# Start-up section of the block: partial page loads, adaLN column sums moved partly to TensorE, and the q and k projections in half-page order

A Trainium2 kernel in raw Bass, reviewed for correctness before it was run.

## The reference

~~~python
import jax, jax.numpy as jnp
from jax import lax
import numpy as np
D_MODEL = 1024
BATCH = 1
SEQ = 256
DEPTH = 1
CHUNK = 64
N_LEFT_CHUNKS = 8
BAND = (N_LEFT_CHUNKS + 1) * CHUNK
ATT_HEADS = 8
HEAD_DIM = 64
ATT_WIDTH = ATT_HEADS * HEAD_DIM
MAX_REL = 128
SGU_BLOCK = 128
SGU_GROUPS = 8
SGU_WIDTH = 512
SGU_GROUP_DIM = SGU_WIDTH // SGU_GROUPS
IN_WIDTH = 3 * ATT_WIDTH + 2 * SGU_WIDTH
N_BRANCHES = 2
N_EXPERTS = 32
TOP_K = 4
D_EXPERT = D_MODEL
SWIGLU_LIMIT = 7.0
SWIGLU_ALPHA = 1.702
EXPERT_BLOCK = 256
N_MOD = 6
EPS = 1e-6
kernel_name = "hybrid_chunk_attn_gmlp_moe_block"
def rmsnorm(x, g):
    xf = x.astype(jnp.float32)
    y = xf * lax.rsqrt(jnp.mean(xf * xf, axis=-1, keepdims=True) + EPS)
    return (y * g.astype(jnp.float32)).astype(x.dtype)
def layernorm(x, g, b):
    xf = x.astype(jnp.float32)
    mu = jnp.mean(xf, axis=-1, keepdims=True)
    var = jnp.mean(jnp.square(xf - mu), axis=-1, keepdims=True)
    y = (xf - mu) * lax.rsqrt(var + EPS)
    return (y * g.astype(jnp.float32) + b.astype(jnp.float32)).astype(x.dtype)
def chunk_attention(q, k, v, rel_bias):
    B, S, _ = q.shape
    n_chunks = S // CHUNK
    q = q.reshape(B, n_chunks, CHUNK, ATT_HEADS, HEAD_DIM)
    k = k.reshape(B, n_chunks, CHUNK, ATT_HEADS, HEAD_DIM)
    v = v.reshape(B, n_chunks, CHUNK, ATT_HEADS, HEAD_DIM)
    pad = ((0, 0), (N_LEFT_CHUNKS, 0), (0, 0), (0, 0), (0, 0))
    kp = jnp.pad(k, pad)
    vp = jnp.pad(v, pad)
    kb = jnp.concatenate([kp[:, j:j + n_chunks] for j in range(N_LEFT_CHUNKS + 1)], axis=2)
    vb = jnp.concatenate([vp[:, j:j + n_chunks] for j in range(N_LEFT_CHUNKS + 1)], axis=2)
    scores = jnp.einsum('bcqhd,bckhd->bchqk', q, kb).astype(jnp.float32) * (HEAD_DIM ** -0.5)
    rel = (N_LEFT_CHUNKS * CHUNK + jnp.arange(CHUNK, dtype=jnp.int32)[:, None]) \
        - jnp.arange(BAND, dtype=jnp.int32)[None, :]
    idx = jnp.clip(rel, -MAX_REL, MAX_REL) + MAX_REL
    bias = rel_bias[:, idx].astype(jnp.float32)
    scores = scores + bias[None, None]
    kpos = jnp.arange(n_chunks, dtype=jnp.int32)[:, None] * CHUNK - N_LEFT_CHUNKS * CHUNK \
        + jnp.arange(BAND, dtype=jnp.int32)[None, :]
    valid = (kpos >= 0)[None, :, None, None, :]
    scores = jnp.where(valid, scores, -1e30)
    p = jax.nn.softmax(scores, axis=-1).astype(v.dtype)
    o = jnp.einsum('bchqk,bckhd->bcqhd', p, vb)
    return o.reshape(B, S, ATT_WIDTH)
def spatial_gating(z, ln_g, ln_b, w_s, b_s):
    B, S, _ = z.shape
    z = jax.nn.gelu(z, approximate=False)
    u, vv = jnp.split(z, 2, axis=-1)
    vv = layernorm(vv, ln_g, ln_b)
    n_blocks = S // SGU_BLOCK
    vv = vv.reshape(B, n_blocks, SGU_BLOCK, SGU_GROUPS, SGU_GROUP_DIM)
    causal = jnp.tril(jnp.ones((SGU_BLOCK, SGU_BLOCK), dtype=w_s.dtype))
    wm = w_s * causal[None]
    s = jnp.einsum('gts,bnsgd->bntgd', wm, vv) + b_s.T[None, None, :, :, None]
    return u * s.reshape(B, S, SGU_WIDTH)
def moe_ffn(h, w_router, b_router, w_gate_up, b_gate_up, w_down, b_down):
    B, S, D = h.shape
    xt = h.reshape(-1, D)
    N = xt.shape[0]
    logits = (xt @ w_router + b_router).astype(jnp.float32)
    top_v, top_i = lax.top_k(logits, TOP_K)
    gates = jax.nn.softmax(top_v, axis=-1).astype(h.dtype)
    n_assign = N * TOP_K
    flat_e = top_i.reshape(-1).astype(jnp.int32)
    flat_tok = jnp.arange(n_assign, dtype=jnp.int32) // TOP_K
    flat_g = gates.reshape(-1)
    order = jnp.argsort(flat_e)
    sorted_e = flat_e[order]
    sorted_tok = flat_tok[order]
    sorted_g = flat_g[order]
    counts = jnp.zeros((N_EXPERTS,), jnp.int32).at[flat_e].add(1)
    padded = (counts + EXPERT_BLOCK - 1) // EXPERT_BLOCK * EXPERT_BLOCK
    pad_end = jnp.cumsum(padded)
    pad_start = pad_end - padded
    start = jnp.cumsum(counts) - counts
    rank = jnp.arange(n_assign, dtype=jnp.int32) - start[sorted_e]
    dest = pad_start[sorted_e] + rank
    n_blocks = -(-n_assign // EXPERT_BLOCK) + N_EXPERTS
    P = n_blocks * EXPERT_BLOCK
    buf_tok = jnp.zeros((P,), jnp.int32).at[dest].set(sorted_tok)
    buf_g = jnp.zeros((P,), h.dtype).at[dest].set(sorted_g)
    block_start = jnp.arange(n_blocks, dtype=jnp.int32) * EXPERT_BLOCK
    block_e = jnp.minimum(jnp.searchsorted(pad_end, block_start, side='right'), N_EXPERTS - 1)
    xb = xt[buf_tok].reshape(n_blocks, EXPERT_BLOCK, D)
    def expert_block(args):
        xblk, e = args
        gu = xblk @ w_gate_up[e] + b_gate_up[e]
        x_glu = jnp.minimum(gu[:, :D_EXPERT], SWIGLU_LIMIT)
        x_lin = jnp.clip(gu[:, D_EXPERT:], -SWIGLU_LIMIT, SWIGLU_LIMIT)
        act = x_glu * jax.nn.sigmoid(SWIGLU_ALPHA * x_glu) * (x_lin + 1)
        return act @ w_down[e] + b_down[e]
    yb = lax.map(expert_block, (xb, block_e)).reshape(P, D)
    out = jnp.zeros_like(xt).at[buf_tok].add(yb * buf_g[:, None])
    return out.reshape(B, S, D)
def setup_inputs(seed: int = 0) -> dict:
    key = jax.random.key(seed)
    ks = jax.random.split(key, 26)
    L, D = DEPTH, D_MODEL
    def nrm(k, shape, scale):
        return jax.random.normal(k, shape, jnp.float32) * scale
    return {
        "x": nrm(ks[0], (BATCH, SEQ, D), 1.0),
        "c": nrm(ks[1], (BATCH, D), 1.0),
        "w_ada": nrm(ks[2], (L, D, N_MOD * D), D ** -0.5),
        "b_ada": nrm(ks[3], (L, N_MOD * D), 0.02),
        "g_pre_mix": 1.0 + nrm(ks[4], (L, D), 0.05),
        "g_post_mix": 1.0 + nrm(ks[5], (L, D), 0.05),
        "w_in": nrm(ks[6], (L, D, IN_WIDTH), D ** -0.5),
        "rel_bias": nrm(ks[7], (L, ATT_HEADS, 2 * MAX_REL + 1), 0.5),
        "sgu_ln_g": 1.0 + nrm(ks[8], (L, SGU_WIDTH), 0.05),
        "sgu_ln_b": nrm(ks[9], (L, SGU_WIDTH), 0.02),
        "w_spatial": nrm(ks[10], (L, SGU_GROUPS, SGU_BLOCK, SGU_BLOCK), 0.5 * SGU_BLOCK ** -0.5),
        "b_spatial": 1.0 + nrm(ks[11], (L, SGU_GROUPS, SGU_BLOCK), 0.1),
        "w_branch_a": nrm(ks[12], (L, ATT_WIDTH, D), ATT_WIDTH ** -0.5),
        "w_branch_b": nrm(ks[13], (L, SGU_WIDTH, D), SGU_WIDTH ** -0.5),
        "w_gate": nrm(ks[14], (L, D, N_BRANCHES * D), D ** -0.5),
        "b_gate": nrm(ks[15], (L, N_BRANCHES * D), 0.02),
        "w_out": nrm(ks[16], (L, D, D), D ** -0.5),
        "g_pre_ffn": 1.0 + nrm(ks[17], (L, D), 0.05),
        "g_post_ffn": 1.0 + nrm(ks[18], (L, D), 0.05),
        "w_router": nrm(ks[19], (L, D, N_EXPERTS), D ** -0.5),
        "b_router": nrm(ks[20], (L, N_EXPERTS), 0.01),
        "w_gate_up": nrm(ks[21], (L, N_EXPERTS, D, 2 * D_EXPERT), D ** -0.5),
        "b_gate_up": nrm(ks[22], (L, N_EXPERTS, 2 * D_EXPERT), 0.02),
        "w_down": nrm(ks[23], (L, N_EXPERTS, D_EXPERT, D), D_EXPERT ** -0.5),
        "b_down": nrm(ks[24], (L, N_EXPERTS, D), 0.02),
    }
def reference(x, c, w_ada, b_ada, g_pre_mix, g_post_mix, w_in, rel_bias, sgu_ln_g, sgu_ln_b,
              w_spatial, b_spatial, w_branch_a, w_branch_b, w_gate, b_gate, w_out,
              g_pre_ffn, g_post_ffn, w_router, b_router, w_gate_up, b_gate_up, w_down, b_down):
    c_act = jax.nn.silu(c)
    for l in range(DEPTH):
        mod = (c_act @ w_ada[l] + b_ada[l])[:, None, :]
        sh1, sc1, gt1, sh2, sc2, gt2 = jnp.split(mod, N_MOD, axis=-1)
        h = rmsnorm(x, g_pre_mix[l]) * (1 + sc1) + sh1
        proj = h @ w_in[l]
        q = proj[..., :ATT_WIDTH]
        k = proj[..., ATT_WIDTH:2 * ATT_WIDTH]
        v = proj[..., 2 * ATT_WIDTH:3 * ATT_WIDTH]
        z = proj[..., 3 * ATT_WIDTH:]
        y_a = chunk_attention(q, k, v, rel_bias[l])
        y_b = spatial_gating(z, sgu_ln_g[l], sgu_ln_b[l], w_spatial[l], b_spatial[l])
        gates = jax.nn.sigmoid(h @ w_gate[l] + b_gate[l])
        g_a, g_b = jnp.split(gates, N_BRANCHES, axis=-1)
        merged = g_a * (y_a @ w_branch_a[l]) + g_b * (y_b @ w_branch_b[l])
        y = rmsnorm(merged @ w_out[l], g_post_mix[l])
        x = x + gt1 * y
        h = rmsnorm(x, g_pre_ffn[l]) * (1 + sc2) + sh2
        y = moe_ffn(h, w_router[l], b_router[l], w_gate_up[l], b_gate_up[l], w_down[l], b_down[l])
        y = rmsnorm(y, g_post_ffn[l])
        x = x + gt2 * y
    return x
_drawn_inputs = setup_inputs
def setup_inputs(seed=0):
    import zlib
    import numpy as np
    out = dict(_drawn_inputs(seed))
    spreads = {}
    factors = {'b_gate': 4.127, 'b_gate_up': 6.096, 'b_down': 8.0, 'sgu_ln_g': 3.2, 'sgu_ln_b': 3.494}
    for name, (base, spread) in spreads.items():
        noise = np.random.default_rng([zlib.crc32(name.encode()), seed]).standard_normal(out[name].shape)
        drawn = base * np.exp(spread * noise) if base else spread * noise
        out[name] = __import__('jax').numpy.asarray(drawn.astype(out[name].dtype))
    for name, factor in factors.items():
        out[name] = (out[name] * factor).astype(out[name].dtype)
    return out
~~~

## The kernel before

This version passed the check below.

Parts that the change does not touch are left out, as marked.

~~~python
from contextlib import ExitStack
import concourse.bass as bass
from concourse import mybir
ALU = mybir.AluOpType
ACT = mybir.ActivationFunctionType
F32 = mybir.dt.float32
I32 = mybir.dt.int32
BF16 = mybir.dt.bfloat16
AX = mybir.AxisListType
P = 128
TOK, D = 256, 1024
TT = TOK // P
KD = D // P
AW = 512
KA = AW // P
HEADS, HD = 8, 64
NREL = 257
GROUPS = 8
NMOD = 6
NEXP, TOPK = 32, 4
F = 1024
TB = 64
NARROW = 32
NBLK = TOK // TB
BR = 256
NBR = F // BR
LIMIT, ALPHA, EPS = 7.0, 1.702, 1e-6
NEG = -1e30
TAKEN, FILLER = -3e38, 3e38
RANK, COUNT = 2 * NEXP, 4 * NEXP
BW = 3 * P
PAGE = 4096
PAIR = 2 * P
RING = 5
PAGES = [("dve", "ada", 1, 0), ("dve", "ada", 1, 1), ("pe", "q", 0, 0), ("dve", "ada", 0, 0), ("dve", "ada", 0, 1)]
PAGES += [("pe", "k", 0, 0), ("pe", "v", 0, 0), ("dve", "ada", 2, 0), ("pe", "vv", 0, 0), ("dve", "ada", 2, 1)]
PAGES += [("pe", "u", 0, 0), ("dve", "ada", 3, 0), ("dve", "ada", 3, 1)]
for _n in range(4):
    PAGES += [("pe", "gate", _n, 0), ("dve", "ada", 4 + _n // 2, _n % 2)]
PAGES += [("pe", "ba", 0, 0), ("pe", "bb", 0, 0), ("pe", "wo", 0, 0), ("pe", "wo", 1, 0)]
IN_COL = {"q": 0, "k": AW, "v": 2 * AW, "u": 3 * AW, "vv": 4 * AW}
EARLY = {0: ((0, 2), (2, 4)), 1: ((0, 2), (2, 3), (3, 4)), 3: ((0, 2), (2, 4))}
FIXED = 4
RUN = (NEXP - FIXED) // 4
RUN_RANK = (3 * RUN, 0, 2 * RUN, RUN)
def bias_rows_of(slot, hh):
    return slice(64 * slot + 32 * hh, 64 * slot + 32 * hh + NBR)
def page_of(name, part=0, half=0):
    return [n for n, pg in enumerate(PAGES) if pg[1:] == (name, part, half)][0]
def consumed(n):
    who, name, i, _ = PAGES[n]
    if who == "dve":
        return "dve_page", sum(1 for pg in PAGES[:n + 1] if pg[0] == "dve")
    if name in ("ba", "bb"):
        return "branch", KD
    if name == "wo":
        return "wo", TT + 1
    turns = {"q": 0, "k": 0, "v": 2}.get(name, 3)
    return "proj", 2 * sum(1 for pg in PAGES[:n + 1] if pg[0] == "pe") + turns
def block_program(nc, x, c, w_ada, b_ada, g_pre_mix, g_post_mix, w_in, rel_rev, sgu_ln_g, sgu_ln_b,
                  w_spatial, b_spatial, w_branch_a, w_branch_b, w_gate, b_gate, w_out, g_pre_ffn,
                  g_post_ffn, w_router, b_router, w_gate_up, b_gate_up, w_down, b_down, out):
    with ExitStack() as ctx:
        def sb(name, shape, dt=F32):
            return ctx.enter_context(nc.sbuf_tensor(name, shape, dt))
        def psum(name, shape):
            return ctx.enter_context(nc.psum_tensor(name, shape, F32))
        def sem(name):
            return ctx.enter_context(nc.semaphore(name))
        arena = sb("arena", [P, 11 * PAGE])
        def page(n, cols=PAGE):
            return arena[:, n * PAGE:n * PAGE + cols]
        def part(start, cols):
# ... lines 74 to 171 left out
        top8 = small[:, 208:224].rearrange("p (t e) -> p t e", t=TT)
        untaken = small[:, 224:296].rearrange("p (t e) -> p t e", t=TT)
        r1 = small[:, 344:352]
        wr_shift_sum = small[:, 296:328]
        expert_rank = small[0:NEXP, 136:137]
        UP, TOKS, TURN = (0, 1), 2, 3
        pp = psum("pp", [P, 4, 512])
        po = psum("po", [P, 4, 512])
        bias_rows = nc.dram_tensor("bias_rows", [HEADS, BW], F32)
        gain2_dram = nc.dram_tensor("gain2_dram", [1, D], F32)
        x1_dram = nc.dram_tensor("x1_dram", [P, TT, D], F32)
        s_page = [sem(f"s_page{i}") for i in range(RING)]
        s_dve_page, s_qsplit = sem("s_dve_page"), sem("s_qsplit")
        s_early = {n: [sem(f"s_early{n}_{i}") for i in range(len(cuts) - 1)] for n, cuts in EARLY.items()}
        s_x, s_c, s_ws, s_bm = sem("s_x"), sem("s_c"), sem("s_ws"), sem("s_bm")
        s_modrows, s_colrows, s_colT, s_cols = sem("s_modrows"), sem("s_colrows"), sem("s_colT"), sem("s_cols")
        s_ln, s_bs, s_wr = sem("s_ln"), sem("s_bs"), sem("s_wr")
        s_brow, s_bfill, s_brows, s_bias, s_bmask = (sem("s_brow"), sem("s_bfill"), sem("s_brows"),
                                                     sem("s_bias"), sem("s_bmask"))
        s_gain = [sem(f"s_gain{i}") for i in range(4)]
        s_gspill, s_places, s_gback = sem("s_gspill"), sem("s_places"), sem("s_gback")
        s_qfix, s_qT = sem("s_qfix"), sem("s_qT")
        s_const, s_pool, s_colsum, s_acc = sem("s_const"), sem("s_pool"), sem("s_colsum"), sem("s_acc")
        s_cT, s_csig, s_cact = sem("s_cT"), sem("s_csig"), sem("s_cact")
        s_adasum, s_mod_a, s_mod_v = sem("s_adasum"), sem("s_mod_a"), sem("s_mod_v")
        s_wsm = sem("s_wsm")
        s_ssx, s_xr, s_xhat, s_xT = sem("s_ssx"), sem("s_xr"), sem("s_xhat"), sem("s_xT")
        s_mixcol, s_hTa, s_hTv = sem("s_mixcol"), sem("s_hTa"), sem("s_hTv")
        s_proj, s_projev = sem("s_proj"), sem("s_projev")
        s_mv, s_lnsq, s_lnn, s_lng, s_lnd = sem("s_mv"), sem("s_lnsq"), sem("s_lnn"), sem("s_lng"), sem("s_lnd")
        s_sgu, s_yb = sem("s_sgu"), sem("s_yb")
        s_score, s_soft, s_exp, s_prob = sem("s_score"), sem("s_soft"), sem("s_exp"), sem("s_prob")
        s_pT, s_pTev, s_pv, s_ya = sem("s_pT"), sem("s_pTev"), sem("s_pv"), sem("s_ya")
        s_br, s_mg, s_merged = sem("s_br"), sem("s_mg"), sem("s_merged")
        s_wo0 = sem("s_wo0")
# ... lines 207 to 241 left out
        def page_src(n):
            _, name, i, half = PAGES[n]
            if name == "ada":
                return ada_v[:, 4 * half:4 * half + 4, i * D:(i + 1) * D]
            if name == "gate":
                return gate_v[:, :, i * 512:(i + 1) * 512]
            if name == "wo":
                return wo_v[:, 4 * i:4 * i + 4, :]
            if name in ("ba", "bb"):
                return {"ba": ba_v, "bb": bb_v}[name]
            return in_v[:, :, IN_COL[name]:IN_COL[name] + AW]
        def page_k(n, k):
            cols = D if PAGES[n][1] in ("ada", "wo", "ba", "bb") else AW
            return page(n % RING)[:, k * cols:(k + 1) * cols]
        def page_landed(eng, n):
            eng.wait_ge(s_page[n % RING], 16 * (n // RING + 1))
        def page_free(eng, n):
            signal, count = consumed(n)
            eng.wait_ge({"dve_page": s_dve_page, "branch": s_br, "wo": s_wo, "proj": s_proj}[signal], count)
        def branch_bank(m):
            return pp[:, (m + 1) % 4, :]
        def xT_bank(k):
            return po[:, k // 2, (k % 2) * TOK:(k % 2 + 1) * TOK]
        block = ctx.enter_context(nc.Block())
        @block.sync
        def _(sp):
            def small_loads(n):
                if n == 0:
                    sp.dma_start(c_rows, c.rearrange("a (k p) -> (a k) p", p=P)).then_inc(s_c, 16)
# ... lines 271 to 276 left out
                if n == 10:
                    sp.dma_start(ln_g, sgu_ln_g[0:1, :].to_broadcast([P, AW])).then_inc(s_ln, 16)
                    sp.dma_start(ln_b, sgu_ln_b[0:1, :].to_broadcast([P, AW])).then_inc(s_ln, 16)
                    for r in range(2):
                        sp.dma_start(bsb[HD * r:HD * r + HD, :, :],
                                     bs_v[r:r + 1].to_broadcast([HD, KA, P])).then_inc(s_bs, 16)
                if n == 14:
                    sp.dma_start(scale, g_pre_ffn[0:1, :].to_broadcast([P, D])).then_inc(s_gain[2], 16)
# ... lines 285 to 294 left out
            for n in range(len(PAGES)):
                small_loads(n)
                if n == page_of("gate", 3):
                    sp.wait_ge(s_sgu, KA // 2)
                    load_gu(1, 1, 1)
                if n == page_of("wo", 0):
                    sp.wait_ge(s_zero, 2)
                    for j in range(2):
                        sp.dma_start(y_sb[j * TB:j * TB + NEXP, :],
                                     b_down[0][:, j * 512:(j + 1) * 512]).then_inc(s_bd, 16)
                if n >= RING:
                    page_free(sp, n - RING)
                if n - RING == page_of("q"):
                    sp.wait_ge(s_qfix, 1)
                src = page_src(n)
                if n in EARLY:
                    for (lo, hi), signal in zip(EARLY[n], s_early[n] + [s_page[n]]):
                        sp.dma_start(page(n)[:, lo * D:hi * D].rearrange("p (k n) -> p k n", k=hi - lo),
                                     src[:, lo:hi, :]).then_inc(signal, 16)
                    continue
                if n == page_of("q"):
                    for half, signal in enumerate((s_qsplit, s_page[n])):
                        cols = slice(half * TOK, (half + 1) * TOK)
                        sp.dma_start(page(n).rearrange("p (k n) -> p k n", k=KD)[:, :, cols],
                                     src[:, :, cols]).then_inc(signal, 16)
                    continue
                sp.dma_start(page(n % RING).rearrange("p (k n) -> p k n", k=src.shape[1]),
                             src).then_inc(s_page[n % RING], 16)
            def load_dlo(slot, e):
                sp.dma_start(dlo_w[slot].rearrange("p (g r) d -> p g (r d)", r=2),
                             dn_v[e, :, 0:2, :]).then_inc(s_dlo[slot], 16)
            def load_dhi(e, r):
                sp.dma_start(dhi_w[:, 2 * r:2 * r + 2, :].rearrange("p k d -> p (k d)"),
                             dn_v[e, :, 2 + r, :]).then_inc(s_dhi[r], 16)
            load_bgu(0, 0)
            load_bgu(1, 1)
            page_free(sp, page_of("gate", 3))
            load_gu(0, 0, 0)
            sp.wait_ge(s_pv, KA)
            load_gu(1, 1, 2)
            page_free(sp, page_of("ba"))
            for slot, i in ((0, 1), (0, 2), (1, 3)):
                load_gu(slot, slot, i)
# ... lines 338 to 340 left out
            load_gu(0, 0, 3)
            page_free(sp, page_of("wo", 1))
            load_gu(1, 1, 0)
            sp.wait_ge(s_spill, 16 * TT)
# ... lines 345 to 396 left out
        def _(pool):
            g = nc.gpsimd
            g.memset(ident[:], 0.0).then_inc(s_pool, 1)
            g.memset(ones[:], 1.0).then_inc(s_pool, 1)
            g.memset(eps_col, EPS).then_inc(s_pool, 1)
            pool.wait_ge(s_pool, 3)
            g.affine_select(out=ident[:], in_=ident[:], compare_op=ALU.not_equal, fill=1.0, base=0,
                            pattern=[[-1, P]], channel_multiplier=1).then_inc(s_const, 1)
            g.iota(tabs[:, 2, :], pattern=[[1, NEXP]], base=0, channel_multiplier=0)
            g.affine_select(out=before, in_=ones[:], compare_op=ALU.is_gt, fill=0.0, base=0,
                            pattern=[[1, P]], channel_multiplier=-1).then_inc(s_const, 1)
            g.iota(iota[:], pattern=[[1, TOK]], base=0, channel_multiplier=0,
                   allow_small_or_imprecise_dtypes=True).then_inc(s_const, 1)
            for group in range(4):
                pool.wait_ge(s_const, 3 + group)
                rows = bias_rows_of(group // 2, group % 2)
                g.tensor_copy(pick[rows, :, :], ident[rows, rows].rearrange("r (i a) -> r i a", a=1).to_broadcast(
                    [NBR, NBR, TB])).then_inc(s_const, 1)
            pool.wait_ge(s_brow, 16)
            g.tensor_copy(brow[:, 0:P - 1], brow[:, P - 1:P].to_broadcast([HEADS, P - 1])).then_inc(s_bfill, 1)
# ... lines 417 to 421 left out
            pool.wait_ge(s_brows, 16)
            pool.wait_ge(s_proj, 4)
            window = bass.AP(bias_rows, 0, [[1, P], [BW, HEADS], [1, TOK]])
            pool.dma_start(bias, window).then_inc(s_bias, 16)
# ... lines 426 to 442 left out
            pool.wait_ge(s_gspill, 16)
            g.memset(grids, -1.0).then_inc(s_pool, 1)
            pool.wait_ge(s_pool, 4)
            g.iota(key_add, pattern=[[-1, NEXP]], base=NEXP - 1, channel_multiplier=0,
                   allow_small_or_imprecise_dtypes=True).then_inc(s_pool, 1)
            g.iota(values[:, 2, :], pattern=[[1, NEXP]], base=0, channel_multiplier=0,
                   allow_small_or_imprecise_dtypes=True)
            for j in range(4):
                g.iota(place_rank[:, j:4 * RUN:4], pattern=[[1, RUN]], base=FIXED + RUN_RANK[j],
                       channel_multiplier=0, allow_small_or_imprecise_dtypes=True)
            pool.wait_ge(s_pool, 5)
            for e in range(FIXED):
                ins = g.memset(key_add[:, e:e + 1], 1e4 * (FIXED - e))
            ins.then_inc(s_places, 1)
            for t in range(TT):
                for half in range(2):
# ... lines 459 to 466 left out
        def _(act):
# ... lines 468 to 471 left out
            act.dma_start(mod_rows, b_ada[:, 0:2 * D].rearrange("a (k p) -> (a k) p", p=P)).then_inc(s_modrows, 16)
            act.wait_ge(s_cact, 1)
            a.activation(c_sig, c_col, ACT.Sigmoid).then_inc(s_csig, 1)
            for half in range(2):
# ... lines 476 to 478 left out
            for t in range(TT):
                a.activation(x_squares, x_sb[:, t, :], ACT.Square, accum_out=ssq[:, t:t + 1]).then_inc(s_act, 1)
                act.wait_ge(s_act, t + 1)
            act.wait_ge(s_pool, 3)
            a.activation(rms[:, 0:2], ssq[:, 0:2], ACT.Sqrt, scale=1.0 / D, bias=eps_col).then_inc(s_ssx, 1)
            act.wait_ge(s_xr, 1)
# ... lines 485 to 487 left out
            def evac(dst, func, n_banks=1, **kw):
                nonlocal bank
                act.wait_ge(s_proj, bank + 1)
                a.activation(dst, pp[:, bank % 4, :], func, **kw).then_inc(s_projev, 1)
                bank += 1
            def heads(buf, b):
                return buf[:, 2 * b:2 * b + 2, :].rearrange("p m t -> p (m t)")
            for k in (0, 1, 2, 3, 6, 7):
                act.wait_ge(s_mixcol, 1 if k < KD // 2 else 2)
                a.activation(hT[:, k, :], xT_bank(k), ACT.Copy, scale=mix_scale[:, k:k + 1]).then_inc(s_hTa, 1)
            for b in range(2):
                evac(heads(qT, b), ACT.Copy, scale=float(HD) ** -0.5)
            for k in (0, 1, 2, 3, 6, 7):
                act.wait_ge(s_mixcol, 3 if k < KD // 2 else 4)
                a.activation(hT[:, k, :], xT_bank(k), ACT.Identity, scale=mix_scale[:, k:k + 1],
                             bias=mix_shift[:, k:k + 1]).then_inc(s_hTa, 1)
            for b in range(2):
                evac(heads(kT, b), ACT.Copy)
            for b in range(2):
                evac(wsT[:, 4 * b:4 * b + 4, :].rearrange("p g t -> p (g t)"), ACT.Copy)
            for t in range(TT):
                evac(v_sb[:, t, :], ACT.Copy)
            act.wait_ge(s_proj, bank + 1)
            a.activation(q_col, pp[:, bank % 4, 0:KA], ACT.Copy, scale=float(HD) ** -0.5).then_inc(s_projev, 1)
            bank += 1
            for t in range(TT):
# ... lines 514 to 526 left out
            def evac_gates(n):
                nonlocal bank
                act.wait_ge(s_proj, bank + 1)
                for i in range(2):
                    m = 2 * n + i
                    ins = a.activation(gates[:, m, :], pp[:, bank % 4, i * TOK:(i + 1) * TOK], ACT.Sigmoid,
                                       bias=bg_col[:, m:m + 1])
                ins.then_inc(s_projev, 1)
                bank += 1
            softmax_exp(0)
# ... lines 537 to 549 left out
            for t in range(TT):
                for half in range(2):
                    act.wait_ge(s_wo, 1 if t == 0 else 2 + half)
                    a.activation(squares[half], po[:, 2 * t + half, :], ACT.Square,
                                 scale=float(D) ** -0.5,
# ... lines 555 to 581 left out
            for j in range(2):
                a.copy(selgT[j * TB:j * TB + NEXP, :, :].rearrange("p t n -> p (t n)"),
                       pp[0:NEXP, TURN, 0:TOK]).then_inc(s_ysb, 1)
            a.preload_act_table(ACT.Sigmoid)
            item = act.alloc_register("act_item")
# ... lines 587 to 639 left out
        def _(dve):
            v = nc.vector
            chain = 0
            def link(ins):
                nonlocal chain
                chain += 1
                ins.then_inc(s_dve, 1)
                dve.wait_ge(s_dve, chain)
            dve.wait_ge(s_cT, 1)
            v.tensor_copy(c_col, pp[:, 0, 0:KD]).then_inc(s_cact, 1)
            dve.wait_ge(s_csig, 1)
            v.tensor_tensor(c_act, c_col, c_sig, ALU.mult).then_inc(s_cact, 1)
            dve.wait_ge(s_cact, 2)
            def rows_landed(pg, k):
                cuts = EARLY.get(pg, ((0, 4),))
                for i, (lo, _) in enumerate(cuts):
                    if k == lo and i < len(cuts) - 1:
                        dve.wait_ge(s_early[pg][i], 16)
                    elif k == lo:
                        page_landed(dve, pg)
            def page_sum(n, half, ks):
                pg = page_of("ada", n, half)
                for k in ks:
                    kk = 4 * half + k
                    rows_landed(pg, k)
                    if kk == 0:
                        link(v.tensor_scalar(acc[:, n % 2, :], page_k(pg, k), c_act[:, kk:kk + 1], None, ALU.mult))
                        for h in range(2 if n >= 2 else 0):
                            rows, cols = slice(32 * h, 32 * h + NMOD), slice(512 * h, 512 * h + 512)
                            ins = v.scalar_tensor_tensor(out=acc[rows, n % 2, cols], in0=bm[h],
                                                         scalar=ident[rows, 32 * h + n:32 * h + n + 1],
                                                         in1=acc[rows, n % 2, cols], op0=ALU.mult, op1=ALU.add)
                        if n >= 2:
                            link(ins)
                        continue
                    ins = v.scalar_tensor_tensor(out=acc[:, n % 2, :], in0=page_k(pg, k), scalar=c_act[:, kk:kk + 1],
                                                 in1=acc[:, n % 2, :], op0=ALU.mult, op1=ALU.add)
                    if k < 3:
                        link(ins)
                    else:
                        ins.then_inc(s_dve_page, 1)
                        dve.wait_ge(s_dve_page, consumed(pg)[1])
            def modulation(n):
                dve.wait_ge(s_bm, 32)
                dve.wait_ge(s_adasum, n - 1)
                for half in range(2):
                    page_sum(n, half, range(4))
            def mod_bank(n):
                return po[:, 2:4, :] if n % 2 == 0 else po[:, 0:2, :]
            def flat2(ap):
                return ap.rearrange("p b n -> p (b n)")
            page_sum(1, 0, range(2))
            dve.wait_ge(s_ssx, 1)
            v.reciprocal(rstd[:, 0:2], rms[:, 0:2]).then_inc(s_xr, 1)
            page_sum(1, 0, range(2, 4))
            dve.wait_ge(s_colT, 1)
            v.tensor_copy(bg_col, pp[:, 1, 0:2 * KD])
            v.tensor_copy(mix_gain, pp[:, 1, 2 * KD:3 * KD]).then_inc(s_cols, 1)
            last = page_of("ada", 1, 1)
            for k in range(4):
                rows_landed(last, k)
                for c_half in range(2):
                    cols = slice(c_half * 512, c_half * 512 + 512)
                    ins = v.scalar_tensor_tensor(out=acc[:, 1, cols], in0=page_k(last, k)[:, cols],
                                                 scalar=c_act[:, 4 + k:5 + k], in1=acc[:, 1, cols],
                                                 op0=ALU.mult, op1=ALU.add)
                    if k < 3:
                        link(ins)
                    elif c_half == 0:
                        ins.then_inc(s_acc, 1)
                    else:
                        ins.then_inc(s_dve_page, 1)
            dve.wait_ge(s_cols, 1)
            for c_half in range(2):
                ks = slice(4 * c_half, 4 * c_half + 4)
                dve.wait_ge(s_colsum, c_half + 1)
                v.scalar_tensor_tensor(out=mix_scale[:, ks], in0=pp[:, 3 - c_half, 4:8], scalar=1.0,
                                       in1=mix_gain[:, ks], op0=ALU.add, op1=ALU.mult).then_inc(s_mixcol, 1)
            dve.wait_ge(s_mixcol, 2)
            dve.wait_ge(s_xT, 1)
            for k in (4, 5):
                v.tensor_scalar(hT[:, k, :], xT_bank(k), mix_scale[:, k:k + 1], None, ALU.mult).then_inc(s_hTv, 1)
            page_sum(0, 0, range(4))
            page_sum(0, 1, range(4))
            for c_half in range(2):
                ks = slice(4 * c_half, 4 * c_half + 4)
                dve.wait_ge(s_adasum, c_half + 1)
                v.tensor_copy(mix_shift[:, ks], pp[:, 3 - c_half, 0:4]).then_inc(s_mixcol, 1)
            dve.wait_ge(s_mixcol, 4)
            for k in (4, 5):
                v.tensor_scalar(hT[:, k, :], xT_bank(k), mix_scale[:, k:k + 1], mix_shift[:, k:k + 1],
                                ALU.mult, ALU.add).then_inc(s_hTv, 1)
            for k in range(KD):
                w_q = page_k(page_of("q"), k)
                if k == 0:
                    ins = v.tensor_scalar(acc[:, 1, 0:AW], w_q, mix_shift[:, k:k + 1], None, ALU.mult)
                else:
                    ins = v.scalar_tensor_tensor(out=acc[:, 1, 0:AW], in0=w_q, scalar=mix_shift[:, k:k + 1],
                                                 in1=acc[:, 1, 0:AW], op0=ALU.mult, op1=ALU.add)
                if k < KD - 1:
                    link(ins)
            ins.then_inc(s_qfix, 1)
            modulation(2)
            dve.wait_ge(s_projev, 9)
            modulation(3)
            for m in range(KA):
                ins = v.tensor_scalar(qT[:, m, :], qT[:, m, :], q_col[:, m:m + 1], None, ALU.add)
            ins.then_inc(s_qT, 1)
            dve.wait_ge(s_projev, 11)
            for t in range(TT):
# ... lines 750 to 775 left out
            def heads_out(m):
                dve.wait_ge(s_pv, m + 1)
                v.tensor_copy(yaT[:, m, :], po[:, 3, 0:TOK]).then_inc(s_ya, 1)
            scores_bias(0)
            scores_bias(1)
# ... lines 781 to 833 left out
            def weigh(t, half):
                cols = slice(half * 512, half * 512 + 512)
                dve.wait_ge(s_sqh, 2 * t + half + 1)
                v.tensor_tensor(h_sb[:, t, cols], po[:, 2 * t + half, :], gain1[:, cols], ALU.mult).then_inc(s_ug, 1)
            def first_part(t, which, first, signal):
                dve.wait_ge(signal, 2 * t + 1)
                v.tensor_scalar(part_ms[:, 2 * which + t:2 * which + t + 1], ssq[:, first + 2 * t:first + 1 + 2 * t], EPS,
                                None, ALU.add).then_inc(s_part, 1)
# ... lines 842 to 889 left out
            for t in range(TT):
                ins = v.tensor_scalar(gate_tab[:, t, :], expo[:, t, :], r1[:, 6 + t:7 + t], None, ALU.mult)
            ins.then_inc(s_gates, 1)
            dve.wait_ge(s_gates, 1)
            dve.wait_ge(s_rank, 1)
            dve.wait_ge(s_const, 7)
            counts = pp[:, 2, COUNT:COUNT + NEXP].rearrange("p (e a) -> p e a", a=1).to_broadcast([P, NEXP, 8])
            steps = iota[:].rearrange("p (a m n) -> p a m n", a=1, n=NARROW)[:, :, :, NARROW - 1]
# ... lines 898 to 932 left out
            def select(places, e):
                dve.wait_ge(s_tabs, 1)
                for t in range(TT):
                    ins = v.tensor_scalar(sel[:, t, :], places, rank[:, t, e], None, ALU.is_equal)
                ins.then_inc(s_sel, 1)
                for t in range(TT):
                    for c in range(2):
                        ins = v.tensor_scalar(selg[:, t, c, :], places, rank[:, t, e], gate_tab[:, t, e], ALU.is_equal,
                                              ALU.mult)
                ins.then_inc(s_selg, 1)
            def blocks(nb, wide, e):
                with dve.Fori(0, nb) as b:
# ... lines 945 to 989 left out
        def _(pe):
            t_ = nc.tensor
            pe.wait_ge(s_const, 1)
            pe.wait_ge(s_c, 16)
            t_.transpose(pp[:, 0, 0:KD], c_rows, ident[0:KD, 0:KD]).then_inc(s_cT, 1)
            pe.wait_ge(s_colrows, 48)
            t_.transpose(pp[:, 1, 0:3 * KD], col_rows, ident[0:3 * KD, 0:3 * KD]).then_inc(s_colT, 1)
            bank = 0
            def next_bank():
                nonlocal bank
                if bank >= 4:
                    pe.wait_ge(s_projev, bank - 3)
                bank += 1
                return pp[:, (bank - 1) % 4, :]
            def column_sums(n, c_half, stop=False):
                for j in range(4):
                    mm = t_.matmul(pp[:, 3 - c_half, 4 * n + j:4 * n + j + 1],
                                   acc[:, n % 2, (4 * c_half + j) * P:(4 * c_half + j + 1) * P], ones[:, 0:1], start=False,
                                   stop=stop and j == 3, skip_group_check=True)
                return mm
            pe.wait_ge(s_modrows, 16)
            for c_half in range(2):
                t_.matmul(pp[:, 3 - c_half, 0:8].rearrange("p (n j) -> p n j", n=2), mod_rows,
                          ident[0:2 * KD, 0:2 * KD].rearrange("p (n j) -> p n j", n=2)[:, :, 4 * c_half:4 * c_half + 4],
                          start=True, stop=False, skip_group_check=True)
            pe.wait_ge(s_pool, 2)
            pe.wait_ge(s_cact, 1)
            pe.wait_ge(s_const, 3)
            def spin(n):
                for _ in range(n):
                    t_.matmul(pp[:, 0, :], ident[:].bitcast(BF16)[:, 0:P], iota[:].bitcast(BF16), start=True, stop=True,
                              skip_group_check=True)
            spin(2)
            for t in range(TT):
                pe.wait_ge(s_xhat, t + 1)
                for k in range(KD):
                    mm = t_.transpose(xT_bank(k)[:, t * P:(t + 1) * P], x_hat[:, t, k * P:(k + 1) * P], ident[:])
            mm.then_inc(s_xT, 1)
            spin(6)
            pe.wait_ge(s_acc, 1)
            column_sums(1, 0).then_inc(s_colsum, 1)
            pe.wait_ge(s_dve_page, 2)
            column_sums(1, 1).then_inc(s_colsum, 1)
            pe.wait_ge(s_cols, 1)
            def modulation_sum(n):
                pe.wait_ge(s_dve_page, 2 * n + 2)
                for half in range(2):
                    mm = t_.matmul(po[:, 2 * (1 - n % 2) + half, :], ones[:], acc[:, n % 2, half * 512:(half + 1) * 512],
                                   start=True, stop=True)
                mm.then_inc(s_adasum, 1)
            def page_T(name):
                pg = page_of(name)
                if name == "q":
                    pe.wait_ge(s_qsplit, 16)
                else:
                    page_landed(pe, pg)
                for b in range(2):
                    if name == "q" and b:
                        page_landed(pe, pg)
                    ps = next_bank()
                    for i in range(2):
                        m = 2 * b + i
                        for k in range(KD):
                            if name in ("q", "k") and m == 0:
                                later = name == "k"
                                if k in (4, 5):
                                    pe.wait_ge(s_hTv, 2 * later + k - 3)
                                else:
                                    pe.wait_ge(s_hTa, 6 * later + (k + 1 if k < 4 else k - 1))
                            mm = t_.matmul(ps[:, i * TOK:(i + 1) * TOK], page_k(pg, k)[:, m * P:(m + 1) * P],
                                           hT[:, k, :], start=(k == 0), stop=(k == KD - 1))
                    mm.then_inc(s_proj, 1)
            def page_rows(name):
                pg = page_of(name)
                page_landed(pe, pg)
                for t in range(TT):
                    ps = next_bank()
                    for k in range(KD):
                        mm = t_.matmul(ps, hT[:, k, t * P:(t + 1) * P], page_k(pg, k), start=(k == 0),
                                       stop=(k == KD - 1))
                    mm.then_inc(s_proj, 1)
            page_T("q")
            pe.wait_ge(s_dve_page, 4)
            for c_half in range(2):
                column_sums(0, c_half, stop=True).then_inc(s_adasum, 1)
            pe.wait_ge(s_mixcol, 4)
            page_T("k")
            pe.wait_ge(s_ws, 16)
            for b in range(2):
                ps = next_bank()
                for i in range(4):
                    mm = t_.transpose(ps[:, i * P:(i + 1) * P], ws[:, 4 * b + i, :], ident[:])
                mm.then_inc(s_proj, 1)
            page_rows("v")
            pe.wait_ge(s_qfix, 1)
            ps = next_bank()
            for m in range(KA):
                mm = t_.matmul(ps[:, m:m + 1], acc[:, 1, m * P:(m + 1) * P], ones[:, 0:1], start=True, stop=True)
            mm.then_inc(s_proj, 1)
            page_rows("vv")
            modulation_sum(2)
            page_T("u")
            modulation_sum(3)
            def spatial():
                pe.wait_ge(s_lnd, TT)
                pe.wait_ge(s_wsm, 1)
                pe.wait_ge(s_mod_v, 1)
                for m in range(KA):
                    for r in range(2):
                        for b in range(TT):
                            g = 2 * m + r
                            col = (m % 2) * TOK + b * P
                            mm = t_.matmul(po[HD * r:HD * r + HD, 2 + m // 2, col:col + P],
                                           vv[:, b, g * HD:(g + 1) * HD], wsT[:, g, :], start=True, stop=True)
# ... lines 1104 to 1120 left out
            def gate_group(n):
# ... lines 1122 to 1125 left out
                for i in range(2):
                    m = 2 * (n % 2) + i
                    for k in range(KD):
                        mm = t_.matmul(ps[:, i * TOK:(i + 1) * TOK], page_k(pg, k)[:, m * P:(m + 1) * P], hT[:, k, :],
                                       start=(k == 0), stop=(k == KD - 1))
                mm.then_inc(s_proj, 1)
            def branch(m, name, src):
                if m >= 4:
                    pe.wait_ge(s_mg, m - 3)
# ... lines 1135 to 1160 left out
            for p in range(KA):
# ... lines 1162 to 1170 left out
                if p == 0:
                    pe.wait_ge(s_yb, KA)
                else:
                    pe.wait_ge(s_ya, p)
# ... lines 1175 to 1182 left out
            branch(3, "bb", ybT)
            pe.wait_ge(s_ya, KA)
            modulation_sum(4)
            pe.wait_ge(s_soft, HEADS)
# ... lines 1187 to 1226 left out
            for k in range(KD):
# ... lines 1228 to 1230 left out
                if k == 1:
                    pe.wait_ge(s_wr2, 1)
                    t_.matmul(pp[:, 3, NEXP:2 * NEXP], ones[:], wr_shift_sum, start=True, stop=True,
                              skip_group_check=True).then_inc(s_rconst, 1)
                    route(0)
            mm.then_inc(s_wo, 1)
            pe.wait_ge(s_const, 7)
            pe.wait_ge(s_chosen, 1)
            t_.matmul(pp[:, 2, RANK:RANK + NEXP], before, chosen[:, 0, :], start=True, stop=True,
                      skip_group_check=True).then_inc(s_gfree, 2)
            t_.matmul(pp[:, 2, RANK + NEXP:COUNT + NEXP].rearrange("p (c e) -> p c e", c=2), ones[:],
                      chosen[:, 0:1, :].to_broadcast([P, 2, NEXP]), start=True, stop=False, skip_group_check=True)
# ... lines 1243 to 1262 left out
            pe.wait_ge(s_nblk, 1)
            def combine(it, last=False):
                pe.wait_ge(s_ysb, it + 1)
                for t in range(TT):
# ... lines 1267 to 1374 left out
_INS = ["x", "c", "w_ada", "b_ada", "g_pre_mix", "g_post_mix", "w_in", "rel_bias", "sgu_ln_g", "sgu_ln_b",
        "w_spatial", "b_spatial", "w_branch_a", "w_branch_b", "w_gate", "b_gate", "w_out", "g_pre_ffn",
        "g_post_ffn", "w_router", "b_router", "w_gate_up", "b_gate_up", "w_down", "b_down"]
_OUTS = [((1, TOK, D), "float32")]
def kernel(**inputs):
# ... lines 1380 to 1385 left out
    for name in _INS:
# ... lines 1387 to 1391 left out
        args.append(nc.dram_tensor(f"in_{name}_dram", a.shape, _mybir.dt.from_np(a.dtype), kind="ExternalInput").ap())
    for i, (shape, dtype) in enumerate(_OUTS):
        dt = _mybir.dt.from_np(_np.dtype(dtype))
        args.append(nc.dram_tensor(f"out_{i}_dram", shape, dt, kind="ExternalOutput").ap())
# ... lines 1396 to 1399 left out
~~~

## The change

The change lets the first six weight pages be consumed piece by piece as their DMAs land, using one `PARTS` table and one `rows_landed` helper that every engine shares. For the second half of the scale modulation, VectorE now sums only the first row block. TensorE multiplies the other three straight from the page with `c_act`, adding into the same PSUM columns. The q and k projections run their contraction in two halves, keeping two banks open, so that matmuls begin once half of the page is in. Extra dummy matmuls keep TensorE busy while it waits.

~~~diff
--- before.py
+++ after.py
@@ -38,9 +38,10 @@
 for _n in range(4):
     PAGES += [("pe", "gate", _n, 0), ("dve", "ada", 4 + _n // 2, _n % 2)]
 PAGES += [("pe", "ba", 0, 0), ("pe", "bb", 0, 0), ("pe", "wo", 0, 0), ("pe", "wo", 1, 0)]
 IN_COL = {"q": 0, "k": AW, "v": 2 * AW, "u": 3 * AW, "vv": 4 * AW}
-EARLY = {0: ((0, 2), (2, 4)), 1: ((0, 2), (2, 3), (3, 4)), 3: ((0, 2), (2, 4))}
+HALVES, TAIL = ((0, 2), (2, 4)), ((0, 2), (2, 3), (3, 4))
+PARTS = {0: HALVES, 1: TAIL, 2: ((0, 4), (4, 8)), 3: HALVES, 4: TAIL, 5: ((0, 4), (4, 8))}
 FIXED = 4
 RUN = (NEXP - FIXED) // 4
 RUN_RANK = (3 * RUN, 0, 2 * RUN, RUN)
 def bias_rows_of(slot, hh):
@@ -180,19 +181,19 @@
         bias_rows = nc.dram_tensor("bias_rows", [HEADS, BW], F32)
         gain2_dram = nc.dram_tensor("gain2_dram", [1, D], F32)
         x1_dram = nc.dram_tensor("x1_dram", [P, TT, D], F32)
         s_page = [sem(f"s_page{i}") for i in range(RING)]
-        s_dve_page, s_qsplit = sem("s_dve_page"), sem("s_qsplit")
-        s_early = {n: [sem(f"s_early{n}_{i}") for i in range(len(cuts) - 1)] for n, cuts in EARLY.items()}
+        s_dve_page = sem("s_dve_page")
+        s_part_in = {n: [sem(f"s_part_in{n}_{i}") for i in range(len(cuts) - 1)] for n, cuts in PARTS.items()}
         s_x, s_c, s_ws, s_bm = sem("s_x"), sem("s_c"), sem("s_ws"), sem("s_bm")
         s_modrows, s_colrows, s_colT, s_cols = sem("s_modrows"), sem("s_colrows"), sem("s_colT"), sem("s_cols")
         s_ln, s_bs, s_wr = sem("s_ln"), sem("s_bs"), sem("s_wr")
         s_brow, s_bfill, s_brows, s_bias, s_bmask = (sem("s_brow"), sem("s_bfill"), sem("s_brows"),
                                                      sem("s_bias"), sem("s_bmask"))
         s_gain = [sem(f"s_gain{i}") for i in range(4)]
         s_gspill, s_places, s_gback = sem("s_gspill"), sem("s_places"), sem("s_gback")
         s_qfix, s_qT = sem("s_qfix"), sem("s_qT")
-        s_const, s_pool, s_colsum, s_acc = sem("s_const"), sem("s_pool"), sem("s_colsum"), sem("s_acc")
+        s_const, s_pool, s_colsum = sem("s_const"), sem("s_pool"), sem("s_colsum")
         s_cT, s_csig, s_cact = sem("s_cT"), sem("s_csig"), sem("s_cact")
         s_adasum, s_mod_a, s_mod_v = sem("s_adasum"), sem("s_mod_a"), sem("s_mod_v")
         s_wsm = sem("s_wsm")
         s_ssx, s_xr, s_xhat, s_xT = sem("s_ssx"), sem("s_xr"), sem("s_xhat"), sem("s_xT")
@@ -254,8 +255,15 @@
             cols = D if PAGES[n][1] in ("ada", "wo", "ba", "bb") else AW
             return page(n % RING)[:, k * cols:(k + 1) * cols]
         def page_landed(eng, n):
             eng.wait_ge(s_page[n % RING], 16 * (n // RING + 1))
+        def rows_landed(eng, n, k):
+            cuts = PARTS.get(n, ((0, KD),))
+            i = [i for i, (lo, hi) in enumerate(cuts) if lo <= k < hi][0]
+            if i < len(cuts) - 1:
+                eng.wait_ge(s_part_in[n][i], 16)
+            else:
+                page_landed(eng, n)
         def page_free(eng, n):
             signal, count = consumed(n)
             eng.wait_ge({"dve_page": s_dve_page, "branch": s_br, "wo": s_wo, "proj": s_proj}[signal], count)
         def branch_bank(m):
@@ -306,18 +314,15 @@
                     page_free(sp, n - RING)
                 if n - RING == page_of("q"):
                     sp.wait_ge(s_qfix, 1)
                 src = page_src(n)
-                if n in EARLY:
-                    for (lo, hi), signal in zip(EARLY[n], s_early[n] + [s_page[n]]):
-                        sp.dma_start(page(n)[:, lo * D:hi * D].rearrange("p (k n) -> p k n", k=hi - lo),
+                if n - RING == page_of("ada", 1, 1):
+                    sp.wait_ge(s_colsum, 2)
+                if n in PARTS:
+                    cols = D if PAGES[n][1] == "ada" else AW
+                    for (lo, hi), signal in zip(PARTS[n], s_part_in[n] + [s_page[n % RING]]):
+                        sp.dma_start(page(n % RING)[:, lo * cols:hi * cols].rearrange("p (k n) -> p k n", k=hi - lo),
                                      src[:, lo:hi, :]).then_inc(signal, 16)
-                    continue
-                if n == page_of("q"):
-                    for half, signal in enumerate((s_qsplit, s_page[n])):
-                        cols = slice(half * TOK, (half + 1) * TOK)
-                        sp.dma_start(page(n).rearrange("p (k n) -> p k n", k=KD)[:, :, cols],
-                                     src[:, :, cols]).then_inc(signal, 16)
                     continue
                 sp.dma_start(page(n % RING).rearrange("p (k n) -> p k n", k=src.shape[1]),
                              src).then_inc(s_page[n % RING], 16)
             def load_dlo(slot, e):
@@ -649,20 +654,13 @@
             v.tensor_copy(c_col, pp[:, 0, 0:KD]).then_inc(s_cact, 1)
             dve.wait_ge(s_csig, 1)
             v.tensor_tensor(c_act, c_col, c_sig, ALU.mult).then_inc(s_cact, 1)
             dve.wait_ge(s_cact, 2)
-            def rows_landed(pg, k):
-                cuts = EARLY.get(pg, ((0, 4),))
-                for i, (lo, _) in enumerate(cuts):
-                    if k == lo and i < len(cuts) - 1:
-                        dve.wait_ge(s_early[pg][i], 16)
-                    elif k == lo:
-                        page_landed(dve, pg)
             def page_sum(n, half, ks):
                 pg = page_of("ada", n, half)
                 for k in ks:
                     kk = 4 * half + k
-                    rows_landed(pg, k)
+                    rows_landed(dve, pg, k)
                     if kk == 0:
                         link(v.tensor_scalar(acc[:, n % 2, :], page_k(pg, k), c_act[:, kk:kk + 1], None, ALU.mult))
                         for h in range(2 if n >= 2 else 0):
                             rows, cols = slice(32 * h, 32 * h + NMOD), slice(512 * h, 512 * h + 512)
@@ -687,29 +685,18 @@
             def mod_bank(n):
                 return po[:, 2:4, :] if n % 2 == 0 else po[:, 0:2, :]
             def flat2(ap):
                 return ap.rearrange("p b n -> p (b n)")
-            page_sum(1, 0, range(2))
             dve.wait_ge(s_ssx, 1)
             v.reciprocal(rstd[:, 0:2], rms[:, 0:2]).then_inc(s_xr, 1)
-            page_sum(1, 0, range(2, 4))
+            page_sum(1, 0, range(4))
+            last = page_of("ada", 1, 1)
+            rows_landed(dve, last, 0)
+            v.scalar_tensor_tensor(out=acc[:, 1, :], in0=page_k(last, 0), scalar=c_act[:, 4:5], in1=acc[:, 1, :],
+                                   op0=ALU.mult, op1=ALU.add).then_inc(s_dve_page, 1)
             dve.wait_ge(s_colT, 1)
             v.tensor_copy(bg_col, pp[:, 1, 0:2 * KD])
             v.tensor_copy(mix_gain, pp[:, 1, 2 * KD:3 * KD]).then_inc(s_cols, 1)
-            last = page_of("ada", 1, 1)
-            for k in range(4):
-                rows_landed(last, k)
-                for c_half in range(2):
-                    cols = slice(c_half * 512, c_half * 512 + 512)
-                    ins = v.scalar_tensor_tensor(out=acc[:, 1, cols], in0=page_k(last, k)[:, cols],
-                                                 scalar=c_act[:, 4 + k:5 + k], in1=acc[:, 1, cols],
-                                                 op0=ALU.mult, op1=ALU.add)
-                    if k < 3:
-                        link(ins)
-                    elif c_half == 0:
-                        ins.then_inc(s_acc, 1)
-                    else:
-                        ins.then_inc(s_dve_page, 1)
             dve.wait_ge(s_cols, 1)
             for c_half in range(2):
                 ks = slice(4 * c_half, 4 * c_half + 4)
                 dve.wait_ge(s_colsum, c_half + 1)
@@ -1014,23 +1001,36 @@
                           start=True, stop=False, skip_group_check=True)
             pe.wait_ge(s_pool, 2)
             pe.wait_ge(s_cact, 1)
             pe.wait_ge(s_const, 3)
-            def spin(n):
+            def spin(n, b=0, first=0):
                 for _ in range(n):
-                    t_.matmul(pp[:, 0, :], ident[:].bitcast(BF16)[:, 0:P], iota[:].bitcast(BF16), start=True, stop=True,
-                              skip_group_check=True)
-            spin(2)
+                    t_.matmul(pp[:, b, first:], ident[:].bitcast(BF16)[:, 0:P], iota[:].bitcast(BF16)[:, first:],
+                              start=(first == 0), stop=True, skip_group_check=True)
+            def direct_sums(k, c_half):
+                for j in range(4):
+                    at = (4 * c_half + j) * P
+                    mm = t_.matmul(pp[:, 3 - c_half, 4 + j:5 + j], page_k(page_of("ada", 1, 1), k)[:, at:at + P],
+                                   c_act[:, 4 + k:5 + k], start=False, stop=False, skip_group_check=True)
+                return mm
+            spin(8)
             for t in range(TT):
                 pe.wait_ge(s_xhat, t + 1)
                 for k in range(KD):
                     mm = t_.transpose(xT_bank(k)[:, t * P:(t + 1) * P], x_hat[:, t, k * P:(k + 1) * P], ident[:])
             mm.then_inc(s_xT, 1)
-            spin(6)
-            pe.wait_ge(s_acc, 1)
-            column_sums(1, 0).then_inc(s_colsum, 1)
+            spin(3)
+            pe.wait_ge(s_cact, 2)
+            for k in (1, 2):
+                rows_landed(pe, page_of("ada", 1, 1), k)
+                for c_half in range(2):
+                    direct_sums(k, c_half)
             pe.wait_ge(s_dve_page, 2)
-            column_sums(1, 1).then_inc(s_colsum, 1)
+            for c_half in range(2):
+                column_sums(1, c_half)
+            rows_landed(pe, page_of("ada", 1, 1), 3)
+            for c_half in range(2):
+                direct_sums(3, c_half).then_inc(s_colsum, 1)
             pe.wait_ge(s_cols, 1)
             def modulation_sum(n):
                 pe.wait_ge(s_dve_page, 2 * n + 2)
                 for half in range(2):
@@ -1038,28 +1038,35 @@
                                    start=True, stop=True)
                 mm.then_inc(s_adasum, 1)
             def page_T(name):
                 pg = page_of(name)
-                if name == "q":
-                    pe.wait_ge(s_qsplit, 16)
-                else:
+                if pg not in PARTS:
                     page_landed(pe, pg)
-                for b in range(2):
-                    if name == "q" and b:
-                        page_landed(pe, pg)
-                    ps = next_bank()
-                    for i in range(2):
-                        m = 2 * b + i
-                        for k in range(KD):
-                            if name in ("q", "k") and m == 0:
-                                later = name == "k"
-                                if k in (4, 5):
-                                    pe.wait_ge(s_hTv, 2 * later + k - 3)
-                                else:
-                                    pe.wait_ge(s_hTa, 6 * later + (k + 1 if k < 4 else k - 1))
-                            mm = t_.matmul(ps[:, i * TOK:(i + 1) * TOK], page_k(pg, k)[:, m * P:(m + 1) * P],
-                                           hT[:, k, :], start=(k == 0), stop=(k == KD - 1))
-                    mm.then_inc(s_proj, 1)
+                    for b in range(2):
+                        ps = next_bank()
+                        for i in range(2):
+                            m = 2 * b + i
+                            for k in range(KD):
+                                mm = t_.matmul(ps[:, i * TOK:(i + 1) * TOK], page_k(pg, k)[:, m * P:(m + 1) * P],
+                                               hT[:, k, :], start=(k == 0), stop=(k == KD - 1))
+                        mm.then_inc(s_proj, 1)
+                    return
+                later = name == "k"
+                banks = [next_bank(), next_bank()]
+                for kh in range(2):
+                    rows_landed(pe, pg, 4 * kh)
+                    for m in range(KA):
+                        for k in range(4 * kh, 4 * kh + 4):
+                            if m == 0 and k in (4, 5):
+                                pe.wait_ge(s_hTv, 2 * later + k - 3)
+                            elif m == 0:
+                                pe.wait_ge(s_hTa, 6 * later + (k + 1 if k < 4 else k - 1))
+                            mm = t_.matmul(banks[m // 2][:, m % 2 * TOK:(m % 2 + 1) * TOK],
+                                           page_k(pg, k)[:, m * P:(m + 1) * P], hT[:, k, :],
+                                           start=(k == 0 and m % 2 == 0), stop=(k == KD - 1),
+                                           skip_group_check=True)
+                        if kh and m % 2:
+                            mm.then_inc(s_proj, 1)
             def page_rows(name):
                 pg = page_of(name)
                 page_landed(pe, pg)
                 for t in range(TT):
@@ -1068,8 +1075,9 @@
                         mm = t_.matmul(ps, hT[:, k, t * P:(t + 1) * P], page_k(pg, k), start=(k == 0),
                                        stop=(k == KD - 1))
                     mm.then_inc(s_proj, 1)
             page_T("q")
+            spin(3, 3, 64)
             pe.wait_ge(s_dve_page, 4)
             for c_half in range(2):
                 column_sums(0, c_half, stop=True).then_inc(s_adasum, 1)
             pe.wait_ge(s_mixcol, 4)
~~~

## The check

The check is the build for the chip, then a run in the instruction-level simulator with its race detector on. The run must end, and the outputs must be finite and agree with the reference within bounds. The ways it can end:

A. it passes
B. a data race: two accesses to the same memory (SBUF, PSUM or DRAM) that nothing orders, a PSUM bank conflict among them
C. a semaphore race: a wait that different increments can meet, or an increment or clear that is not ordered with a wait and can change what the wait sees
D. deadlock or hang: instructions wait on each other for ever, whether the build finds the cycle, the simulator stops, or the run times out
E. NaN or inf turns up in an output or on the way
F. wrong values: finite, but they differ from the reference by more than the check allows
G. a read of memory that was never written or still holds another tile's data, or an access out of bounds
H. the build refuses the kernel: no space, an operand or instruction that the hardware rules do not allow, or a check of the builder such as low-precision accumulation
I. the chip stops the program with an error

## The review, before the run

**Page slots, highest risk.** Page 1 now has two readers. VectorE reads row block 0 and signals `s_dve_page` = 2. TensorE reads blocks 1 to 3 in `direct_sums`. Page 6 reuses the slot. SP waits for `page_free(sp, 1)` (count 2) and for the new `sp.wait_ge(s_colsum, 2)`, which rides on the last `direct_sums(3, 1)` matmul. Both readers are covered.

TensorE's wait `s_page[1] >= 16` also precedes that signal, so page 6's increments cannot meet it.

Slot 0: page 5 loads after `s_dve_page >= 1`. Its first half has its own semaphore and its second takes `s_page[0]` to 32, which is what `page_landed(pe, 5)` asks for.

Slot 2: page 7 waits for `s_proj >= 2` and `s_qfix`. VectorE's `w_q` reads have no direct landing wait. They follow `s_adasum >= 2`, which TensorE raises after waiting for both q parts.

Slot 4: page 4 has three parts, and page 9 waits for `s_dve_page >= 4`.

**Counts.** `s_dve_page` goes 1 (page 0), 2 (the single `scalar_tensor_tensor`), 3, 4, matching `consumed`. `s_colsum` gets 2 and `s_adasum` gets 2 from `column_sums(0, ...)`. In `page_T`, `if kh and m % 2` fires for m = 1 and m = 3, so `s_proj` still gets two per page. The `s_hTa` waits are 1..4, 5, 6, then 7..10, 11, 12. The `s_hTv` waits are 1, 2, then 3, 4.

**acc[:, 1].** The new VectorE operation follows a wait on `s_dve_page >= 1`, so its read of `acc` is ordered. The q-fix overwrite comes after VectorE waits for `s_colsum` 2, which follows TensorE's reads.

**hT rewrite.** ScalarE rewrites hT only after its two q evacuations (`s_proj` 2). VectorE rewrites blocks 4 and 5 after `s_adasum` 2, which follows all q matmuls. Safe.

**PSUM banks 0 and 1 (q), 2 and 3 (k).** Each bank holds two interleaved groups. `start=(k == 0 and m % 2 == 0)` clears the whole bank once, as the Trainium skill's PSUM page describes for a first matmul. The odd m then finds clear bits in columns 256:512 and overwrites, even after `spin` filled bank 0. A start on every m would have been harmless here at k = 0, but not required. Neither `next_bank()` call needs a wait (bank < 4). Bank 1 is rewritten after `s_cols`, and banks 2 and 3 after `s_mixcol` 4. ScalarE reads bank 0 while TensorE finishes bank 1.

**spin(3, 3, 64).** It writes bank 3, columns 64:512, with `start=False`, while columns 0:8 hold live sums. No bits are cleared there. Those columns were cleared by the `mod_rows` start, so the first pass overwrites and the next two add finite numbers. The widths agree: 448 of 512 bf16 columns. VectorE's read of bank 3 for `mix_scale` is finished, through `s_mixcol`, then `s_hTa`, then the q matmuls. The k projection later clears the bank.

**Arithmetic.** `direct_sums` uses `c_act[:, 4 + k:5 + k]` with local block k and lands in column 4 + j. That equals the former `acc` route for contraction block 4 + k. Blocks 0..4 come through `acc` and 5..7 directly, with none missed or doubled. TensorE waits for `s_cact` 2 first.

**Deadlock.** Pages 0 to 4 load with no waits. `s_colsum` needs only those pages, x and the small rows, and `s_xhat` and `s_colT` need nothing from page 6. VectorE raises `s_cols` before it waits for `s_colsum`. No cycle was found.

**Build.** Semaphores rise by two net (eight part semaphores replace six). All interleaved matmuls carry `skip_group_check=True`. Shapes of the part DMAs match, `[P, 4, 512]` for q and k. Omitted lines could still name `s_acc` or the old helper, which is a small residual risk.

The least trusted place is the two-group accumulation in `page_T`, with the `start=False` spin next to live sums.

A 0.87, B 0.03, C 0.02, D 0.02, E 0.01, F 0.02, G 0.01, H 0.02, I 0.00

Forecast: A.

## The result

The version passed the check. It also gave the right result on a Trainium2 chip.

## An earlier try

An earlier version of this change gave wrong values:

~~~text
output 0 (1, 256, 1024): relative error 1.146e-01 (under 2e-2 is asked for); farthest at (0, 186, 396): -3.4645047187805176 for 0.043154120445251465
~~~

From that version to this one:

~~~diff
--- before.py
+++ after.py
@@ -999,19 +999,19 @@
                 t_.matmul(pp[:, 3 - c_half, 0:8].rearrange("p (n j) -> p n j", n=2), mod_rows,
                           ident[0:2 * KD, 0:2 * KD].rearrange("p (n j) -> p n j", n=2)[:, :, 4 * c_half:4 * c_half + 4],
                           start=True, stop=False, skip_group_check=True)
             pe.wait_ge(s_pool, 2)
             pe.wait_ge(s_cact, 1)
             pe.wait_ge(s_const, 3)
             def spin(n, b=0, first=0):
                 for _ in range(n):
                     t_.matmul(pp[:, b, first:], ident[:].bitcast(BF16)[:, 0:P], iota[:].bitcast(BF16)[:, first:],
-                              start=True, stop=True, skip_group_check=True)
+                              start=(first == 0), stop=True, skip_group_check=True)
             def direct_sums(k, c_half):
                 for j in range(4):
                     at = (4 * c_half + j) * P
                     mm = t_.matmul(pp[:, 3 - c_half, 4 + j:5 + j], page_k(page_of("ada", 1, 1), k)[:, at:at + P],
                                    c_act[:, 4 + k:5 + k], start=False, stop=False, skip_group_check=True)
                 return mm
             spin(8)
             for t in range(TT):
                 pe.wait_ge(s_xhat, t + 1)
@@ -1056,19 +1056,20 @@
                     rows_landed(pe, pg, 4 * kh)
                     for m in range(KA):
                         for k in range(4 * kh, 4 * kh + 4):
                             if m == 0 and k in (4, 5):
                                 pe.wait_ge(s_hTv, 2 * later + k - 3)
                             elif m == 0:
                                 pe.wait_ge(s_hTa, 6 * later + (k + 1 if k < 4 else k - 1))
                             mm = t_.matmul(banks[m // 2][:, m % 2 * TOK:(m % 2 + 1) * TOK],
                                            page_k(pg, k)[:, m * P:(m + 1) * P], hT[:, k, :],
-                                           start=(k == 0), stop=(k == KD - 1), skip_group_check=True)
+                                           start=(k == 0 and m % 2 == 0), stop=(k == KD - 1),
+                                           skip_group_check=True)
                         if kh and m % 2:
                             mm.then_inc(s_proj, 1)
             def page_rows(name):
                 pg = page_of(name)
                 page_landed(pe, pg)
                 for t in range(TT):
                     ps = next_bank()
                     for k in range(KD):
                         mm = t_.matmul(ps, hT[:, k, t * P:(t + 1) * P], page_k(pg, k), start=(k == 0),
~~~

## Why

**What decides.** The earlier try differs from this version in two `start` flags and in nothing else. It gave a relative error of 1.146e-01, and this version passes. Both flags follow the rule in the Trainium skill's PSUM page: a start matmul clears the written-bits of the whole 2 KiB bank on the quadrants it writes, not only of its own columns. The next non-start matmul on a cleared column overwrites.

**Two open groups in a bank.** `banks[m // 2]` gives m = 0 and m = 1 one bank, in columns 0:256 and 256:512. The new order runs k = 0..3 for every m, then k = 4..7. With `start=(k == 0)`, the first matmul of m = 1 clears the bits of columns 0:256, which hold the half sum of m = 0. At k = 4, m = 0 would overwrite that half sum, and m = 2 loses its own in the same way. In q and in k the even m would keep only blocks 4 to 7.

`start=(k == 0 and m % 2 == 0)` clears once, before anything in the bank is live. Odd m then finds its bits clear, overwrites at k = 0 and adds from there. The old loop could start every m, because it finished all eight k of one m before the next began.

**The spin beside live columns.** `spin(3, 3, 64)` writes columns 64:512 of bank 3, but a start there clears columns 0:8 as well. Columns 0:4 hold the `b_ada` part of the shift, put there by the `mod_rows` matmul. The following `column_sums(0, 0)` has `start=False` and one matmul per column, so it would replace that bias instead of adding to it. `start=(first == 0)` is false for `first` = 64, so this spin clears no bits. The spun values are rubbish but finite, and the k projection starts bank 3 afresh at m = 2.

**Page 1's second reader.** `s_dve_page` reaches 2 after VectorE has read row block 0 alone, yet that count is what `page_free` asks for before page 6 takes the slot. TensorE may still be reading blocks 1 to 3. `sp.wait_ge(s_colsum, 2)` closes this, since the second increment rides on the last `direct_sums(3, 1)` matmul. Without it the page 6 load could overwrite those blocks (not run).

**The split sum.** Row block 0 of the page goes through `acc`, and blocks 1, 2 and 3 go straight to columns 4:8 with `c_act[:, 4 + k:5 + k]`. Each block is counted once. VectorE reads bank 3 after `s_colsum` 1, when, of the scale sums, TensorE has only those in bank 2 left to add to.

**hT and the counts.** The q group raises `s_proj` at m = 1 and m = 3 of the second half, still two per page. ScalarE rewrites hT only after its second q evacuation, when all q matmuls are done. VectorE rewrites blocks 4 and 5 after `s_adasum` 2, which follows them in TensorE's order.

**What is not settled.** The two flags were changed together, so no run shows how much of the error each caused. No run shown leaves out the `s_colsum` wait.

## On a chip

The version also gave the right result on a Trainium2 chip, so that much is not open. By the Trainium skill's PSUM page, a chip raises no error when one group clears another's bits, and the bits persist from earlier kernels. In the code shown, the `mod_rows` matmuls and the first matmuls of m = 0 and m = 2 in q and k start their banks, so these sums do not depend on that left-over state.

## The review in hindsight

The forecast was right. What decided it was reading `start=(k == 0 and m % 2 == 0)` as one clear per bank, with odd m overwriting onto clear bits, and seeing that the `start=False` spin leaves the live sums of bank 3 alone. It also named these two as the least trusted place, and both are where the earlier try differed.

There is one real flaw. The review says "A start on every m would have been harmless here at k = 0, but not required." That is false, and it is one of the two flags of the earlier try that gave wrong values. The sentence assumes that m = 0 has nothing to lose when m = 1 starts. The loop order shows otherwise: `for kh in range(2)` is outermost, so m = 0 has added k = 0..3 and still waits for k = 4..7 when m = 1 issues its k = 0. Applied to a version with a start on every m, the same remark would have let the fault through.

## What to carry to other kernels

When a loop is reordered so that two accumulation groups in one PSUM bank and quadrant are open at once, recheck every start flag: of the matmuls of these groups, only the first issued in that bank and quadrant may start, and the groups must also use disjoint columns. Flags that were right when each group finished before the next began can become wrong without any change to them. Treat a dummy matmul in the same way: its start clears the bits of the whole bank on the quadrants it writes, live columns included, however few columns it writes.
